# A change to a kernel

A Trainium2 kernel in raw Bass. Each change is traced through the code before it is run; then its result is given, and at the end why.

## The inputs

From the reference program:

~~~python
D_MODEL = 1024
BATCH = 1
SEQ = 512
DEPTH = 1
PLE_DIM = 256
D_FF = 2816
MLA_HEADS = 8
MLA_NOPE = 64
MLA_ROPE = 32
MLA_QK = MLA_NOPE + MLA_ROPE
MLA_V = 64
MLA_Q_RANK = 256
MLA_KV_RANK = 128
ROPE_THETA = 10000.0
DIFF_HEADS = 4
DIFF_QK = 64
DIFF_V = 2 * DIFF_QK
MIX_WIDTH = MLA_HEADS * MLA_V + DIFF_HEADS * DIFF_V
IN_SIZES = (MLA_Q_RANK, MLA_KV_RANK, MLA_ROPE,
            DIFF_HEADS * 2 * DIFF_QK, DIFF_HEADS * 2 * DIFF_QK, DIFF_HEADS * DIFF_V)
N_IN = sum(IN_SIZES)
IN_OFFSETS = [int(v) for v in np.cumsum(IN_SIZES)[:-1]]
Q_BLOCK = 128
EPS = 1e-6
CHUNK = 64
N_META = 16
HEAD_DIM = 64
ROPE_DIM = HEAD_DIM // 4
ROPE_THETA_2 = 500000.0
SB_HEADS = 8
DSA_HEADS = 8
KV_LATENT = 128
NOPE_DIM = HEAD_DIM - ROPE_DIM
IDX_HEADS = 8
IDX_DIM = 64
TOPK_MAX = 256
N_GROUPS = 4
EXP_PER_GROUP = 8
N_EXPERTS = N_GROUPS * EXP_PER_GROUP
TOP_E = 2
D_EXPERT = 512
EXPERT_BLOCK = 128
NORM_EPS = 1e-6
SB_W = SB_HEADS * HEAD_DIM
DSA_W = DSA_HEADS * HEAD_DIM
def setup_inputs(seed=0):
    out = dict(first_inputs(seed))
    for name, value in second_inputs(seed + 1).items():
        if name != "x":
            out[name + "_2"] = value
    return out
def setup_inputs(seed=0):
    import zlib
    import numpy as np
    out = dict(_drawn_inputs(seed))
    spreads = {}
    factors = {'g_ffn1': 2.9,
     'g_q_lat': 8.0,
     'g_kv_lat': 4.904,
     'g_mla_q': 8.0,
     'g_mla_k': 7.337,
     'g_diff_q': 3.609,
     'g_diff_k': 3.032,
     'g_diff_sub': 3.057,
     'g_ffn2': 3.96,
     'g_ple_in': 6.951,
     'b_ple_gate': 6.067,
     'g_ple_out': 3.373,
     'norm_mix_g_2': 3.454,
     'b_group_2': 48.168,
     'b_router_2': 41.064,
     'norm_final_g_2': 8.1,
     'norm_ffn_g_2': 8.0}
    for name, (base, spread) in spreads.items():
        noise = np.random.default_rng([zlib.crc32(name.encode()), seed]).standard_normal(out[name].shape)
        drawn = base * np.exp(spread * noise) if base else spread * noise
        out[name] = __import__('jax').numpy.asarray(drawn.astype(out[name].dtype))
    for name, factor in factors.items():
        out[name] = (out[name] * factor).astype(out[name].dtype)
    return out
~~~

## The kernel

This version passes the check below. Parts that the changes do not touch are left out, as marked.

~~~python
from contextlib import ExitStack
import numpy as np
import concourse.bass as bass
from concourse import mybir
from concourse.bass import ds
F32 = mybir.dt.float32
I32 = mybir.dt.int32
U32 = mybir.dt.uint32
ALU = mybir.AluOpType
ACT = mybir.ActivationFunctionType
AX = mybir.AxisListType.X
P = 128
D = 1024
MLA_STAGE = 1
PROJ2_STAGE = 0
KD = D // P
S1 = 512
# ... lines 18 to 23 left out
NT = len(OUT_TILES)
# ... lines 25 to 33 left out
EXPERTS, GROUPS, PER_GROUP, DE = 32, 4, 8, 512
ROWS = P // 2
BASE = EXPERTS // 2
SPILL = (2 * S1 - EXPERTS) // ROWS
PAIRS = BASE + SPILL
# ... lines 39 to 41 left out
    def psum(self, PS, bank, lo=0, hi=P):
# ... lines 43 to 49 left out
    def matmul(self, nc, PS, bank, lhsT, rhs, start, stop, lo=0, m=P):
        for c in range(self.cuts):
            last = nc.tensor.matmul(PS[lo:lo + m, bank + c, 0:self.n], lhsT,
                                    rhs[:, c * self.n:(c + 1) * self.n], start=start, stop=stop)
        return last
# ... lines 55 to 59 left out
    def after(self, k=1):
# ... lines 61 to 81 left out
GAINS = (("g_ffn1", 8), ("g_mix", 8), ("g_ffn2", 8), ("g_ple_in", 8), ("b_ple_gate", 8), ("g_ple_out", 8),
         ("norm_mix_g_2", 8), ("norm_ffn_g_2", 8), ("g_q_lat", 2), ("g_kv_lat", 1), ("g_diff_sub", 1), ("g_diff_q", 1), ("g_diff_k", 1),
         ("mla_q_nope", 1), ("mla_q_rope", 1), ("mla_k_nope", 1), ("mla_k_rope", 1),
         ("router_bias", 36), ("lambda_q1", 64), ("lambda_k1", 64), ("lambda_q2", 64), ("lambda_k2", 64))
def gain_columns(inputs):
# ... lines 87 to 95 left out
    got["router_bias"] = np.tile(bias[None], (P, 1))
# ... lines 97 to 148 left out
def program(nc, I, out, dbg=None, stop=99):
    ctx = ExitStack()
    with ctx:
        HT0, XN0, WS0, CONST0 = 0, 4224, 8448, 14592
        WORK0, WORDS = 16512, 53200
        M = ctx.enter_context(nc.sbuf_tensor("M", [P, WORDS], F32))
        PS = ctx.enter_context(nc.psum_tensor("PS", [P, 8, 512], F32))
        def at(off, *shape, rows=(0, P), dt=None):
            size = int(np.prod(shape))
            assert off + size <= WORDS, (off, size)
            ap = M[rows[0]:rows[1], off:off + size]
            if dt is not None:
                ap = ap.bitcast(dt)
            if len(shape) == 2:
                return ap.rearrange("p (a b) -> p a b", b=shape[1])
            if len(shape) == 3:
                return ap.rearrange("p (a b c) -> p a b c", b=shape[1], c=shape[2])
            return ap
        hT = at(HT0, KD, S2)
        h1 = hT[:, :, META:S2]
        xnT = at(XN0, KD, S2)
# ... lines 170 to 172 left out
        cursor = [CONST0]
# ... lines 174 to 177 left out
        C = {n: const(w) for n, w in SHAPE_CONSTS}
        SHAPE_COLS, GAIN0 = cursor[0] - CONST0, cursor[0]
# ... lines 180 to 196 left out
        def wcols(name, lo, n):
            w = I[name]
            return w.rearrange("(a p) n -> p a n", p=P)[:, :, lo:lo + n] if isinstance(lo, int) \
                else w.rearrange("(a p) n -> p a n", p=P)[:, :, ds(lo, n)]
        def bc(ap, n):
            return ap.unsqueeze(len(ap.shape)).to_broadcast(list(ap.shape) + [n])
        def over(ap, a):
            return ap.unsqueeze(1).to_broadcast([ap.shape[0], a, ap.shape[1]])
        def sems(*names):
            return [sem(n) for n in names]
        tp_ready, tp_free, gains_in = sems("tp_ready", "tp_free", "gains_in")
# ... lines 208 to 215 left out
        def after(e, s, k=1):
# ... lines 217 to 227 left out
        def norm_front_act(act, src, squares, ready, lo=0):
# ... lines 229 to 231 left out
        def norm_front_pool(pool, squares):
            base = count("pool", sq_ready)
            after("pool", sq_ready, KD)
            for a in range(1, FOLDED):
                pool.wait_ge(sq_ready, base + a + 1)
# ... lines 237 to 244 left out
        def raw_tile_pe(pe, which, bank, w, first=0, last_row=KD):
# ... lines 246 to 260 left out
        def keep_busy(products, bank):
            for _ in range(products):
                nc.tensor.matmul(PS[:, bank, :], ident, at(CONST0, 4 * P), start=True, stop=True)
        def norm_pe(pe, G, squares, raw=None):
            pe.wait_ge(sq_ready, after("pe", sq_ready, KD))
            G.matmul(nc, PS, 6, ones, squares[:, KD - 1, :], False, True).then_inc(ss_ready, 1)
            if raw is None:
                keep_busy(3, 3)
            else:
                raw_tile_pe(pe, *raw)
        def norm_act(act, G, src, squares=None, row_done=None):
# ... lines 272 to 275 left out
            nc.scalar.activation(G.row(lnv[:, 0:G.T]), G.psum(PS, 6), ACT.Ln, bias=eps_col, scale=1.0 / D)
# ... lines 277 to 294 left out
        def gate_weights_sp(sp):
            ring = rings["sp"]
            for n in range(1, KD):
                s, ready, use = ring.chunk()
                sp.wait_ge(w_used[s], use)
                sp.dma_start(slot(s, 0, KD, P), wcols("w_ple_gate", n * P, P)).then_inc(w_ready[s], 16)
                if n == 3:
                    sp.dma_start(RAW_MIX2_W, w2cols(OFF["qb"], P)).then_inc(raw_in, 16)
        def gate_tiles_pe(pe, tiles_done):
            ring, base = rings["pe"], count("pe", acc_free)
            for n in range(1, KD):
                s, ready, use = ring.chunk()
                pe.wait_ge(w_ready[s], ready)
                pe.wait_ge(acc_free, base + n + 1)
# ... lines 309 to 364 left out
        prow, pT, WP = at(XN0, 4, 256), at(XN0 + 1024, 2, S1), at(XN0 + 2048, 2, D)
# ... lines 366 to 369 left out
        def ple_rows_sp(sp):
            sp.wait_ge(block_done, 2 * 14 * FPAIRS)
            sp.dma_start(prow, I["p"][0].rearrange("(t p) d -> p t d", p=P)).then_inc(pload, 16)
            sp.dma_start(WP, I["w_ple_proj"].rearrange("(a p) n -> p a n", p=P)).then_inc(pload, 16)
# ... lines 374 to 393 left out
        def ple_rows_act(act):
# ... lines 395 to 402 left out
            nc.scalar.activation(lnv[:, 0:S1], PS[:, PBANK, :], ACT.Ln, bias=eps_col, scale=1.0 / D)
# ... lines 404 to 420 left out
        def ffn_first_sp(sp, gate, up):
            for m in range(3):
                sp.dma_start(raw(m), wcols((gate, up)[m % 2], m // 2 * 2 * P, 2 * P)).then_inc(wf_ready[m], 16)
        def ffn_sp(sp, gate, up, down):
# ... lines 425 to 428 left out
            for m in range(3, MATS):
# ... lines 430 to 436 left out
                if m < 2 * FPAIRS:
                    sp.dma_start(raw(m), wcols((gate, up)[m % 2], m // 2 * 2 * P, 2 * P)).then_inc(wf_ready[m % 3], 16)
                else:
                    j, q = DOWN_CHUNKS[m - 2 * FPAIRS]
                    lo, n = DOWN_PARTS[q]
                    rows = I[down].rearrange("(a p) n -> p a n", p=P)[:, 2 * lo:2 * (lo + n), 2 * P * j:2 * P * (j + 1)]
# ... lines 443 to 446 left out
            sp.dma_start(RAW_FFN_W, wcols(("w_in", "w_ple_gate")[rnd], 0, P)).then_inc(raw_in, 16)
# ... lines 448 to 571 left out
            nc.vector.tensor_tensor(wsum(m, "S1"), A(1, 0), A(1, 1), ALU.add).then_inc(weights_summed, 1)
# ... lines 573 to 692 left out
        xrow = at(WORK0, 4, D)
        X_BANKS, X_LAG, X_IN = 4, 3, (32, 16)
        def load_sp(sp):
            sp.dma_start(ident, I["shape_consts"][:, 0:P]).then_inc(x_in[0], 16)
            for half in range(2):
                cols = slice(half * D // 2, (half + 1) * D // 2)
                sp.dma_start(xrow[:, :, cols], I["x"][0].rearrange("(t p) d -> p t d", p=P)[:, :, cols]
                             ).then_inc(x_in[half], 16)
            sp.dma_start(at(GAIN0, GAIN_COLS), I["gain_columns"]).then_inc(gains_in, 16)
            ffn_first_sp(sp, "w_ffn1_gate", "w_ffn1_up")
            sp.dma_start(at(CONST0 + P, SHAPE_COLS - P), I["shape_consts"][:, P:SHAPE_COLS]).then_inc(consts_in, 16)
            sp.dma_start(hT[:, :, 0:META], I["meta_columns"]).then_inc(consts_in, 16)
        def load_pe(pe):
# ... lines 706 to 722 left out
            keep_busy(4, 7)
# ... lines 724 to 728 left out
        def load_dve(dve):
# ... lines 730 to 734 left out
            dve.wait_ge(gains_in, 16)
# ... lines 736 to 741 left out
        SQ, RS = at(WORK0 + 19456, 4, S1), at(WORK0 + 21504, 4, S1)
# ... lines 743 to 746 left out
        WQ, WKV = at(WORK0 + 27648, 2, 768), at(WORK0 + 29184, D)
# ... lines 748 to 824 left out
                            last = nc.tensor.matmul(PS[:, bank, :], WQ[:, a, job["lo"]:job["lo"] + P], qlat[:, a, :],
                                                    start=a == 0, stop=a == 1)
                    else:
                        last = nc.tensor.matmul(PS[:, bank, :], WKV[:, job["lo"]:job["lo"] + P], kvlat, start=True,
                                                stop=True)
# ... lines 830 to 896 left out
        def proj1_act(act):
# ... lines 898 to 923 left out
            def roots(r):
# ... lines 925 to 936 left out
                for k in range(2):
                    rs = RS[:, 2 * (r % 2) + k, :]
                    nc.scalar.activation(rs, rs, ACT.Exp, scale=-0.5).then_inc(j_rs, 1)
# ... lines 940 to 1022 left out
        def proj1_sp(sp):
            ring = rings["sp"]
            w_in = I["w_in"].rearrange("(a p) n -> p a n", p=P)
# ... lines 1026 to 1029 left out
            sp.dma_start(WQ, I["w_q_up"].rearrange("(a p) n -> p a n", p=P)).then_inc(wqkv_in, 16)
            sp.dma_start(WKV, I["w_kv_up"]).then_inc(wqkv_in, 16)
            sp.dma_start(dist, I["c_dist"]).then_inc(tables_in, 16)
            sp.dma_start(cos1, I["c_cos1"]).then_inc(tables_in, 16)
            sp.dma_start(sin1, I["c_sin1"]).then_inc(tables_in, 16)
# ... lines 1035 to 1062 left out
        def mla_heads_pe(pe):
# ... lines 1064 to 1073 left out
            def turn(n):
                bank = slot_free(MSLOT["p", n])
                pe.wait_ge(p_ready, n + 1)
                for t in range(4):
                    last = nc.tensor.transpose(PS[:, bank, t * P:(t + 1) * P], PM1[:, n % 3, t * P:(t + 1) * P], ident)
                last.then_inc(pt_ready, 1)
# ... lines 1080 to 1103 left out
            for n in range(32):
                turn(n)
# ... lines 1106 to 1127 left out
        def mla_heads_dve(dve):
# ... lines 1129 to 1132 left out
            def turned(what, dest, source):
                dve.wait_ge(pt_ready, MSLOT[what] + 1)
                nc.vector.tensor_copy(dest, source).then_inc(pt_copied, 1)
# ... lines 1136 to 1138 left out
            def out_columns(j):
                turned(("o", j), RECM[:, j % 2, :], PS[:, 3 + MSLOT["o", j] % 3, :])
# ... lines 1141 to 1148 left out
            for n in range(32):
# ... lines 1150 to 1152 left out
                turned(("p", n), PTM[:, n % 3, :], PS[:, 3 + MSLOT["p", n] % 3, :])
# ... lines 1154 to 1166 left out
        def diff_heads_pe(pe):
# ... lines 1168 to 1179 left out
            def turn(n):
                bank = slot_free(DSLOT["p", n])
                pe.wait_ge(d_c, n + 1)
                for t in range(4):
                    last = nc.tensor.transpose(PS[:, bank, t * P:(t + 1) * P], XD[:, 2 * (n % 3), t * P:(t + 1) * P],
                                               ident)
                last.then_inc(d_pt, 1)
# ... lines 1187 to 1205 left out
            for n in range(16):
                if n + 2 < 16:
                    scores(n + 2)
                turn(n)
# ... lines 1210 to 1215 left out
        def diff_heads_act(act):
# ... lines 1217 to 1222 left out
            def turned(what, dest, source):
                act.wait_ge(d_pt, DSLOT[what] + 1)
                nc.scalar.activation(dest, source, ACT.Copy).then_inc(d_copied, 1)
            def out_columns(j):
                turned(("o", j), mixT[:, 4:8, j * P:(j + 1) * P],
                       PS[:, 4 + DSLOT["o", j] % 2, :].rearrange("p (i q) -> p i q", i=4))
            exponentials(0)
            for n in range(16):
                if n + 1 < 16:
                    exponentials(n + 1)
                turned(("p", n), PTD[:, n % 3, :], PS[:, 4 + DSLOT["p", n] % 2, :])
# ... lines 1234 to 1294 left out
        def out_weights_sp(sp):
            ring = rings["sp"]
            for j in range(DPAIRS):
                s, ready, use = ring.chunk()
                sp.wait_ge(w_used[s], use)
                sp.dma_start(slot(s, 0, KD, 2 * P), wcols("w_out", 2 * P * j, 2 * P)).then_inc(w_ready[s], 16)
# ... lines 1301 to 1452 left out
        def ple_sp(sp):
            gate_weights_sp(sp)
            sp.dma_start(cos2, I["c_cos2"]).then_inc(tables_in, 16)
            sp.dma_start(sin2, I["c_sin2"]).then_inc(tables_in, 16)
# ... lines 1457 to 1512 left out
        MB = at(WORK0 + 18400, 4, S2)
        YA, YB = at(WORK0 + 21040, 4, S2), at(WORK0 + 23152, 4, S2)
        cidk = at(WORK0 + 25264, S2)
        SCR = WORK0 + 25792
        R1, R2, R3 = at(SCR, 2, S2), at(SCR + 1056, 2, S2), at(SCR + 2112, 2, S2)
        KIW, KRW, CKVW = at(SCR + 3168, KD, P), at(SCR + 4192, KD, P), at(SCR + 5216, KD, P)
# ... lines 1519 to 1525 stand in the diff
        c_out, r_x, r_rot, r_out, v2_ready, v2_free = sems("c_out", "r_x", "r_rot", "r_out", "v2_ready", "v2_free")
        ck_ready, ck_out = sems("ck_ready", "ck_out", )
        b_ready, b_free = sems("b_ready", "b_free")
        credits += [(c_out, 2), (r_out, 2), (v2_free, 2), (b_free, 2)]
        W2 = I["w_in_2"].rearrange("(a p) n -> p a n", p=P)
        def w2cols(lo, n):
            return W2[:, :, lo:lo + n]
        def proj2_sp(sp):
# ... lines 1534 to 1545 left out
            sp.dma_start(WUK.rearrange("p (h d) -> p h d", h=8)[:, :, 16:64],
                         I["w_uk_2"].rearrange("h c d -> c h d")).then_inc(small_in, 16)
            sp.dma_start(WUV.rearrange("p (h d) -> p h d", h=8),
                         I["w_uv_2"].rearrange("h c d -> c h d")).then_inc(small_in, 16)
            sp.dma_start(cidk, I["c_cidk"]).then_inc(small_in, 16)
# ... lines 1551 to 1736 left out
        def rope2_dve(dve, k, wait, dest, G=G2, lo=0):
# ... lines 1738 to 1871 left out
        def stick_pe(pe):
# ... lines 1873 to 1964 left out
            for u in range(STEPS):
                if u == 0:
                    keep_busy(1, 7)
                later(u)
                if u == 0:
                    keep_busy(1, 7)
# ... lines 1971 to 2127 left out
        def dsa_pe(pe):
# ... lines 2129 to 2152 left out
            def turn(n):
                j, h = E_UNITS[n]
                bank = slot_free(SLOT["p", n])
                pe.wait_ge(e_p, n + 1)
                for t in range(unit_keys(n)):
                    lo = META + P * t
                    last = nc.tensor.transpose(PS[:, bank, t * P:(t + 1) * P], PX[j % 2][:, h, lo:lo + P], ident)
                last.then_inc(e_pt, 1)
# ... lines 2161 to 2192 left out
            keep_busy(1, 7)
            for n, (j, h) in enumerate(E_UNITS):
# ... lines 2195 to 2197 left out
                turn(n)
                if n == 0:
                    keep_busy(1, 7)
# ... lines 2201 to 2228 left out
        def dsa_dve(dve):
# ... lines 2230 to 2239 left out
            def turned(what, dest, source):
                dve.wait_ge(e_pt, SLOT[what] + 1)
                nc.vector.tensor_copy(dest, source).then_inc(e_copied, 1)
# ... lines 2243 to 2245 left out
            def out_columns(j):
                turned(("o", j), OS[:, j % 2, :], PS[:, slot_bank(SLOT["o", j]), :])
# ... lines 2248 to 2255 left out
            for n, (j, h) in enumerate(E_UNITS):
# ... lines 2257 to 2261 left out
                turned(("p", n), PTX[:, n % 3, 0:w], PS[:, bank, 0:w])
# ... lines 2263 to 2266 left out
                if h == 7:
                    bank = slot_bank(SLOT["m", j])
                    turned(("m", j), MT[:, j % 2, 0:P], PS[:, bank, 0:P])
# ... lines 2270 to 2314 left out
        def gates_sp(sp):
# ... lines 2316 to 2319 left out
            for n, (i, side) in enumerate(UNITS):
# ... lines 2321 to 2326 left out
                sp.dma_start(slot(s, 2048, 4, 2 * P), wcols(("w_up_a_2", "w_up_b_2")[side], 2 * P * i, 2 * P)
# ... lines 2328 to 2411 left out
        def gates_dve(dve):
# ... lines 2413 to 2454 left out
            def z(n, mt, part):
                lo = META + HN2 * part
                return ZT[:, 2 * UNITS[n][0] + mt, lo:lo + HN2]
            for n, (i, side) in enumerate(UNITS):
# ... lines 2459 to 2516 left out
                sig(3)
                dve.drain()
                gated(0, 1, 3, GU2[:, 1, :])
                if n == READY:
                    weight_sums(n + 1, "g")
                weight_sums(n + 1, "u")
# ... lines 2523 to 2545 stand in the diff
                    last = nc.tensor.transpose(PS[:, 2 + 2 * (t % 2) + a // 4, (a % 4) * P:(a % 4) * P + P],
                                               HN[:, t, a * P:(a + 1) * P], ident)
                    if a % 4 == 3:
                        last.then_inc(ut_ready, 1)
            def logits(t):
# ... lines 2551 to 2565 stand in the diff
            nc.scalar.preload_act_table_set(LN)
            act.wait_ge(ss_set, 1)
            act.dma_start(u_dram[S1:S1 + 1, :], CMP[0:1, 0:D]).then_inc(u_stored, 16)
            def store(t):
                act.wait_ge(un_ready, t + 1)
                act.dma_start(u_dram[P * t:P * t + P, :], UN[t]).then_inc(u_stored, 16)
            for n, (t, half) in enumerate(HN_JOBS):
# ... lines 2573 to 2581 stand in the diff
                nc.scalar.activation(C5["rs"][:, t:t + 1], C5["ss"][:, t:t + 1], ACT.Ln, bias=eps_col, scale=1.0 / D)
                act.drain()
                nc.scalar.activation(C5["rs"][:, t:t + 1], C5["rs"][:, t:t + 1], ACT.Exp, scale=-0.5).then_inc(rs5, 1)
                if t < NT - 1:
                    nc.scalar.preload_act_table_set(LN)
            store(NT - 1)
        def out_dve(dve, choose):
            nc.vector.memset(CMP[:, 0:D], 0.0)
            dve.drain().then_inc(ss_set, 1)
            dve.wait_ge(rw_in, 48)
            nc.vector.tensor_tensor(RW, RW, bc(g["norm_ffn_g_2"], 36), ALU.mult)
            dve.drain()
            def turned(t):
                for c in range(2):
                    dve.wait_ge(ut_ready, 2 * t + c + 1)
                    nc.vector.tensor_copy(UT[:, 4 * c:4 * c + 4, P * t:P * t + P],
                                          PS[:, 2 + 2 * (t % 2) + c, :].rearrange("p (a n) -> p a n", n=P)).then_inc(ut_out, 1)
            def normed(t):
                dve.wait_ge(rs5, t + 1)
# ... lines 2601 to 2616 stand in the diff
            pool.drain().then_inc(zeroed, 1)
            proj2_pool(pool)
            stick_pool(pool)
            dsa_pool(pool); stage(pool, "pool"); stage(pool, "pool")
        def mix2_pe(pe):
            norm_pe(pe, G2, SQ_PLE, (RAW_MIX2, 0, RAW_MIX2_W, 2)); proj2_pe(pe)
            stick_pe(pe)
# ... lines 2624 to 2632 left out
        def mix2_dve(dve):
            norm_dve(dve, G2, hT, g["norm_mix_g_2"])
            raw_scaled_dve(dve, RAW_MIX2, 0, R1[:, 0, META:S2], META)
            selection = Selection(dve)
            proj2_dve(dve, selection)
            stick_dve(dve, selection)
            dsa_dve(dve)
            gates_dve(dve); stage(dve, "dve")
            out_dve(dve, lambda lo, n: choose_dve(dve, lo, n)); stage(dve, "dve")
# ... lines 2642 to 2655 stand in the diff
        AH = at(RG0 + 3700, 2, NT * PAIRS)
        sc0 = [WORK0 + 34976]
        def small(*shape, dt=None):
            n = int(np.prod(shape))
            sc0[0] += n
            assert sc0[0] <= WORDS
            return at(sc0[0] - n, *shape, dt=dt)
        LG, LG2 = small(NT, 40), small(NT, 40)
# ... lines 2664 to 2666 left out
        T96, E12 = at(RG0 + 4096, 2, NT, 32), at(RG0 + 4416, 2, NT, 32)
        T48, ES, EARLIER = T96[:, 0], at(RG0 + 4736, NT + 1, 32), at(RG0 + 5120, 2 * NT, 32)
        NOV = small(32)
        BE = [small(32), small(32)]
        C5 = {n: small(NT) for n in ("gsum", "ex", "den", "ga1", "ga2", "ss", "rs")}
        C10 = {n: small(2 * NT) for n in ("rank", "pair", "half", "ob", "q", "in", "eid", "step", "last", "top")}
        LAST_PAIR = small(1)
        STEP64 = small(8)
# ... lines 2675 to 2684 stand in the diff
        routing_given, routing_made, rows_named = sems("routing_given", "routing_made", "rows_named")
        last_added, = sems("last_added")
        last_gates, LAST_GATES_MADE = raw_done, RAWS + 1
        w1_in = [sem(f"w1_in{c}") for c in range(2)]
        w3_in0, w3_in1, w2_in0, w2_in1 = sems("w3_in0", "w3_in1", "w2_in0", "w2_in1")
        w2_in = (w2_in0, w2_in1)
        w3_in = (w3_in0, w3_in1)
# ... lines 2692 to 2698 left out
        spare_in, SPARE_IN0 = masks_in, 16 * 6
        U_STORED = 16 * (NT + 1)
        ZERO = at(WORK0 + 35328, D // 4)
        def zero_rows_pool(pool):
            nc.gpsimd.memset(ZERO, 0.0)
            pool.drain()
            pool.dma_start(y_dram.rearrange("(c r) (k d) -> (r k) c d", r=32, k=4),
                           ZERO.unsqueeze(1).to_broadcast([P, 2 * S1 // 32, D // 4])).then_inc(y_st, 16)
            pool.wait_ge(y_st, 16)
        def route_sp(sp):
            sp.wait_ge(stage_done, WORKERS * (PROJ2_STAGE + 3))
            sp.dma_start(GROW, I["norm_ffn_g_2"].to_broadcast([P, D])).then_inc(rw_in, 16)
            sp.dma_start(RW[:, :, 32:36], wcols("w_group_2", 0, 4)).then_inc(rw_in, 16)
            sp.dma_start(RW[:, :, 0:32], wcols("w_router_2", 0, 32)).then_inc(rw_in, 16)
        def route_act(act):
            act.wait_ge(choice_in, 1)
            nc.scalar.activation(GE, GE, ACT.Exp).then_inc(choice_out, 1)
            act.wait_ge(choice_in, 2)
            nc.scalar.activation(C5["ex"], C5["ex"], ACT.Exp).then_inc(choice_out, 1)
        def transpose_rows(pe, gathered):
            pe.wait_ge(g_in, gathered)
            for a in range(KD):
                last = nc.tensor.transpose(PS[:, a // 4, (a % 4) * P:(a % 4) * P + P],
# ... lines 2722 to 2728 stand in the diff
            nc.tensor.matmul(PS[:, 0, 0:wide], C["before"], columns, start=True, stop=False)
            for k in range(1, NT + 1):
                last = nc.tensor.matmul(PS[:, 0, 32 * k:wide], ones, columns[:, 0:wide - 32 * k], start=False, stop=k == NT)
            last.then_inc(routing_made, 1)
            keep_busy(6, 7)
            for j in range(2):
# ... lines 2735 to 2740 left out
            keep_busy(5, 7)
            transpose_rows(pe, 16)
        def choose_dve(dve, lo, n):
            tiles = slice(lo, lo + n)
            def then(ins):
                dve.drain()
                return ins
            tt, stt = nc.vector.tensor_tensor, nc.vector.scalar_tensor_tensor
            def by_eight(ap):
                return ap.rearrange("p t (g e) -> p (t g) e", e=8)
            def flat(ap):
                return ap.rearrange("p t g -> p (t g)")
# ... lines 2753 to 2759 stand in the diff
                values, dest = by_eight(logits[:, tiles, :]), by_eight(CHOICE[:, j, tiles, :])
                best, place = flat(BEST[:, j, tiles, :]), flat(PLACE[:, j, tiles, :])
                then(nc.vector.reduce_max(best, values, axis=AX))
                then(tt(dest, values, bc(best, 8), ALU.is_equal))
                then(tt(dest, dest, order, ALU.mult))
                then(nc.vector.reduce_max(place, dest, axis=AX))
                then(tt(dest, dest, bc(place, 8), ALU.is_equal))
                if j == 0:
                    then(stt(by_eight(LG2[:, tiles, :]), dest, -BIG, values, ALU.mult, ALU.add))
            for j in range(2):
                ins = tt(E12[:, j, tiles, :].rearrange("p t (g e) -> p t g e", g=4),
                         CHOICE[:, 0, tiles, 32:36].unsqueeze(3).to_broadcast([P, n, 4, 8]),
                         CHOICE[:, j, tiles, 0:32].rearrange("p t (g e) -> p t g e", g=4), ALU.mult)
            then(ins)
            ins = tt(ES[:, tiles, :], E12[:, 0, tiles, :], E12[:, 1, tiles, :], ALU.add)
            if lo + n == NT:
                ins.then_inc(routing_given, 1)
        def route_dve(dve):
            def then(ins):
                dve.drain()
                return ins
# ... lines 2781 to 2787 stand in the diff
                return column.rearrange("p (j t) -> p j t", j=2)
            flat96 = T96.rearrange("p j t e -> p (j t) e")
            counted = float(8 * 8 + 8)
            then(tt(BY_GROUP, PLACE[:, :, :, 0:4], by_choice_group, ALU.mult))
            then(nc.vector.reduce_sum(by_choice(C10["eid"]), BY_GROUP, axis=AX))
            then(stt(by_choice(C10["eid"]), PLACE[:, 0, :, 4].unsqueeze(1).to_broadcast([P, 2, NT]), -8.0,
                     by_choice(C10["eid"]), ALU.mult, ALU.subtract))
            ts_(C10["half"], C10["eid"], float(BASE) - counted, float(ROWS), ALU.is_ge, ALU.mult)
            then(ts_(C10["eid"], C10["eid"], counted, None, ALU.add))
            then(stt(C10["pair"], C10["half"], -float(BASE) / ROWS, C10["eid"], ALU.mult, ALU.add))
            ts_(C10["step"], C10["pair"], -1.0, float(BASE - 1), ALU.mult, ALU.add)
# ... lines 2799 to 2803 left out
            tt(T96, E12, PS[:, 0, 0:32 * NT].rearrange("p (t e) -> p t e", t=NT).unsqueeze(1).to_broadcast([P, 2, NT, 32]),
# ... lines 2805 to 2812 left out
            stt(C10["in"], C10["q"], -float(ROWS), C10["rank"], ALU.mult, ALU.add)
            stt(C10["half"], C10["q"], 0.0, C10["half"], ALU.is_equal, ALU.mult)
# ... lines 2815 to 2818 left out
            then(stt(C10["ob"], C10["q"], 0.0, C10["ob"], ALU.is_gt, ALU.mult))
# ... lines 2820 to 2826 left out
            tt(GE, LG[:, :, 32:36], bc(BEST[:, 0, :, 4], 4), ALU.subtract).then_inc(choice_in, 1)
            then(tt(BY_GROUP, BEST[:, :, :, 0:4], by_choice_group, ALU.mult))
            then(nc.vector.reduce_sum(by_choice(C10["top"]), BY_GROUP, axis=AX))
            then(tt(C5["ex"], C10["top"][:, NT:2 * NT], C10["top"][:, 0:NT], ALU.subtract)).then_inc(choice_in, 1)
            dve.wait_ge(choice_out, 1)
            then(nc.vector.reduce_sum(C5["gsum"], GE, axis=AX))
            nc.vector.reciprocal(C5["gsum"], C5["gsum"])
            dve.wait_ge(choice_out, 2)
            then(ts_(C5["den"], C5["ex"], 1.0, None, ALU.add))
# ... lines 2836 to 2838 left out
            stt(BT, PS[:, 2, 0:PAIRS], 2.0 * S1, SECOND, ALU.add, ALU.add).then_inc(rows_named, 1)
# ... lines 2840 to 2846 left out
            then(nc.vector.reciprocal(C5["den"], C5["den"]))
            then(tt(C5["ga1"], C5["gsum"], C5["den"], ALU.mult))
            tt(C5["ga2"], C5["ga1"], C5["ex"], ALU.mult)
            cmp3 = CMP[:, 384:384 + 32 * SPILL].rearrange("p (b e) -> p b e", e=32)
            ts_(PAIRS_F[:, 0:1], ends[:, 31:32], float(BASE), None, ALU.add)
# ... lines 2852 to 2854 left out
            for k in range(2):
                nc.vector.memset(EBF[:, k, 0:1], float(BASE - 1 + BASE * k))
# ... lines 2857 to 2860 left out
            for j in range(2):
                stt(C10["last"][:, NT * j:NT * j + NT], C10["pair"][:, NT * j:NT * j + NT], LAST_PAIR, C5[f"ga{j + 1}"],
                    ALU.is_equal, ALU.mult)
            dve.drain()
        def pairs_of(eng):
            return eng.value_load(PAIRS_I[0:1, 0:1], min_val=BASE, max_val=PAIRS)
        AHEAD = BASE - 2
        def experts_sp(sp):
            def up_part(dest, e, part):
                tiles = slice(part * KD // 2, (part + 1) * KD // 2)
                sp.dma_start(dest, expert("w3_2", e, KD)[:, tiles, :]).then_inc(w3_in[part], 16)
            def spare_part(n, e, part):
                tiles = slice(part * KD // 2, (part + 1) * KD // 2)
                sp.dma_start(SPARE[n], expert("w3_2", e, KD)[:, tiles, :]).then_inc(spare_in, 16)
            def up_weights(experts, of=(0, 1)):
                for part in range(2):
                    for k in of:
                        up_part(W3B[k][:, part * KD // 2:(part + 1) * KD // 2, :], experts[k], part)
            def down_weights(experts):
                for part in range(2):
                    for k in range(2):
                        sp.dma_start(W2B[k][:, 2 * part:2 * part + 2, :],
                                     expert("w2_2", experts[k], 4)[:, 2 * part:2 * part + 2, :]).then_inc(w2_in[part], 16)
            def gate_weights(c, experts, of=(0, 1)):
                for k in of:
                    sp.dma_start(W1B[c][k], expert("w1_2", experts[k], KD)).then_inc(w1_in[c], 16)
            def others(i, experts):
                sp.wait_ge(h_done, i)
                up_weights(experts)
                sp.wait_ge(y_done, i)
                down_weights(experts)
            def pair(i, c):
                sp.wait_ge(h_one, i)
                gate_weights(c, (i + 1, i + (BASE + 1)))
# ... lines 2895 to 2917 stand in the diff
            with sp.Fori(1, AHEAD // 2 - 1) as i:
                pair(i * 2 + 1, 0)
                pair(i * 2 + 2, 1)
            pair(AHEAD - 1, 0)
            others(AHEAD, (AHEAD, AHEAD + BASE))
            last = sp.value_load(PAIRS_I[0:1, 1:2], min_val=1, max_val=SPILL + 1)
            with sp.Fori(0, last) as i:
                experts = [sp.value_load(EBI[0:1, k, ds(i, 1)], min_val=0, max_val=EXPERTS - 1) for k in range(2)]
                sp.wait_ge(h_one, i + (BASE - 1))
                gate_weights(0, experts)
                others(i + (BASE - 1), experts)
        def expert(name, e, tiles):
            w = I[name][e:e + 1] if isinstance(e, int) else I[name][ds(e, 1)]
            return w.rearrange("o (p a) n -> p (o a) n", p=P)
        credits += [(x_tp, 1), (h_mul, 1), (y_cp, 1)]
        def gather_rows(pool, b):
            nc.gpsimd.tensor_copy(IDX, BT[:, b:b + 1] if isinstance(b, int) else BT[:, ds(b, 1)])
            pool.drain()
            nc.gpsimd.indirect_dma_start(
                out=XG, out_offset=None, in_=u_dram,
                in_offset=bass.IndirectOffsetOnAxis(ap=IDX.bitcast(U32), axis=0),
                bounds_check=S1 - 1, oob_is_err=False).then_inc(g_in, 16)
        def scatter_rows(pool, b):
            nc.gpsimd.tensor_copy(IDY, YT[:, ds(b, 1)])
            pool.drain()
            nc.gpsimd.indirect_dma_start(
                out=y_dram, out_offset=bass.IndirectOffsetOnAxis(ap=IDY.bitcast(U32), axis=0), in_=YO, in_offset=None,
# ... lines 2945 to 2949 left out
        def experts_pool(pool):
# ... lines 2951 to 2959 left out
            pool.wait_ge(y_cp, rest + (BASE - 1))
            scatter_rows(pool, rest + (BASE - 3))
            pool.wait_ge(y_st, rest * 16 + 16 * (BASE - 1))
            pool.sem_inc(rows_stored, 1)
        LAST_BANKS = (0, 2, 5, 0)
        def experts_pe(pe):
            def both(bank, wide, weights, a, start, stop):
                for k in range(2):
                    last = nc.tensor.matmul(PS[ROWS * k:ROWS * k + ROWS, bank, :],
                                            wide[:, a * P + ROWS * k:a * P + ROWS * k + ROWS], weights(k),
                                            start=start, stop=stop)
                return last
# ... lines 2972 to 2978 stand in the diff
                pe.wait_ge(w1_in[c], loaded)
                for a in range(KD):
                    last = both(2, XT_, lambda k: W1B[c][k][:, a, :], a, a == 0, a == KD - 1)
                last.then_inc(h_one, 1)
                for a in range(KD):
                    if a % (KD // 2) == 0:
                        pe.wait_ge(w3_in[a * 2 // KD], i * 32 + 32)
                    last = both(3, XT_, lambda k: third(k, a), a, a == 0, a == KD - 1)
                last.then_inc(h_done, 1)
            def w2(i):
# ... lines 2989 to 2995 left out
                for a in range(4):
                    if a % 2 == 0:
                        pe.wait_ge(w2_in[a // 2], i * 32 + 32)
                    for half in range(2):
                        last = both(5 + half, HTT, lambda k: W2B[k][:, a, 512 * half:512 * half + 512], a,
                                    a == 0, a == 3)
# ... lines 3002 to 3008 stand in the diff
            with pe.Fori(1, AHEAD // 2) as i:
                for c in range(2):
                    w1_w3(i * 2 + c, c, i * 32 + 32)
                    transpose_rows(pe, i * 32 + (16 * c + 32))
                    w2(i * 2 + c)
            rest = pe.value_load(PAIRS_I[0:1, 1:2], min_val=1, max_val=SPILL + 1)
# ... lines 3015 to 3020 left out
            for t in range(NT):
                for j in range(2):
                    last = nc.tensor.matmul(PS[:, 7, P * t:P * t + P], LAST_SLOTS[2 * t + j], ident, start=j == 0, stop=j == 1)
# ... lines 3024 to 3028 left out
            for t in range(NT):
                if t > 2:
                    pe.wait_ge(hsum, t - 2)
                for half in range(2):
                    last = nc.tensor.matmul(PS[:, LAST_BANKS[t] + half, :], LAST_GATES[:, P * t:P * t + P],
                                            YO[:, 512 * half:512 * half + 512], start=True, stop=True)
                last.then_inc(last_added, 1)
        def experts_act(act):
            nc.scalar.preload_act_table_set(SILU)
            pairs = pairs_of(act)
            def rows_out():
                nc.scalar.activation(YO.rearrange("p (c n) -> p c n", c=2), PS[:, 5:7, :], ACT.Copy).then_inc(y_cp, 1)
# ... lines 3041 to 3050 left out
        def experts_dve(dve):
# ... lines 3052 to 3058 left out
            def turned(i):
                dve.wait_ge(h_tp, i + 1)
                nc.vector.tensor_copy(HTT, PS[:, 4, :]).then_inc(h_cp, 1)
            rows_in(1)
            with dve.Fori(0, pairs_of(dve) - 1) as i:
                hidden(i)
                rows_in(i + 2)
                turned(i)
            dve_last = pairs_of(dve) - 1
            for t in range(NT):
                for j in range(2):
                    n = NT * j + t
                    ins = nc.vector.tensor_scalar(LAST_SLOTS[2 * t + j], C["iota"], C10["in"][:, n:n + 1],
                                                  C10["last"][:, n:n + 1], ALU.is_equal, ALU.mult)
            ins.then_inc(routing_given, 1)
            dve.wait_ge(routing_made, 3)
            nc.vector.tensor_copy(LAST_GATES, PS[:, 7, :]).then_inc(last_gates, 1)
            hidden(dve_last)
            turned(dve_last)
        def final_dve(dve):
            def normed(t):
                if t == 0:
                    dve.wait_ge(gains_in, 32)
                dve.wait_ge(frs, FRS0 + t + 1)
                nc.vector.scalar_tensor_tensor(CG[t][:, 0, :], HN[:, t, :], C5["rs"][:, t:t + 1], GFIN,
                                               ALU.mult, ALU.mult).then_inc(fout, 1)
            def weighted(t):
                dve.wait_ge(comb_in[t], COMB_IN[t])
                for j in range(2):
                    nc.vector.scalar_tensor_tensor(HN[:, t, :], CG[t][:, j, :], C5[f"ga{j + 1}"][:, t:t + 1],
# ... lines 3089 to 3104 left out
        def final_act(act):
            nc.scalar.preload_act_table_set(LN_EXP)
            for t in range(NT):
                act.wait_ge(hsum, t + 1)
                nc.scalar.activation(JUNK, HN[:, t, :], ACT.Square, accum_out=C5["ss"][:, t:t + 1])
                act.drain()
                nc.scalar.activation(C5["rs"][:, t:t + 1], C5["ss"][:, t:t + 1], ACT.Ln, bias=eps_col, scale=1.0 / D)
                act.drain()
                nc.scalar.activation(C5["rs"][:, t:t + 1], C5["rs"][:, t:t + 1], ACT.Exp, scale=-0.5).then_inc(frs, 1)
        OUT_DMAS = NT
        COMB_IN = (X_IN[0] + 16, X_IN[1] + 16, 16, 16)
        def moe_sp(sp):
            route_sp(sp)
            experts_sp(sp)
            sp.wait_ge(rows_stored, ROWS_STORED)
# ... lines 3120 to 3125 stand in the diff
                    sp.dma_start(out[0, P * t:P * t + P, :], CG[t][:, 0, :]).then_inc(out_done, 16)
        def moe_pool(pool):
            first_rows_pool(pool); stage(pool, "pool")
            experts_pool(pool)
            if dbg is not None: stage(pool, "pool")
        def moe_pe(pe):
            route_pe(pe); stage(pe, "pe")
# ... lines 3133 to 3170 left out
        def _(act):
            load_act(act)
            if stop > 1:
                norm_act(act, G1, h1)
                act.wait_ge(gains_in, 16)
# ... lines 3176 to 3196 left out
        def _(sp):
            for s, n in credits:
                sp.sem_inc(s, n)
# ... lines 3200 to 3212 left out
def kernel(**inputs):
# ... lines 3214 to 3217 left out
    I = {n: nc.dram_tensor(n, a.shape, F32, kind="ExternalInput").ap() for n, a in arrays.items()}
    out = nc.dram_tensor("out", (1, S1, D), F32, kind="ExternalOutput").ap()
    program(nc, I, out)
# ... lines 3221 to 3235 left out
~~~

## The check

Each version is built for the chip and then run in the instruction-level simulator with its race detector on. The run must end, and the outputs must be finite and agree with the reference within bounds. A version can fail by a data race, a semaphore race, a deadlock, NaN or inf, wrong values, a read of memory that it has not written, or a refusal by the build. The simulator fills memory that was never written with NaN and refuses most reads of bytes that still belong to an earlier tile.

## Change 1, to the kernel above

~~~diff
--- before.py
+++ after.py
@@ -1519,7 +1519,7 @@
         WUK, WUV = at(SCR + 6304, 4 * P), at(SCR + 6816, S1)
         WIT = at(SCR + 7536, S2)[0:8]
         ZT = at(WORK0 + 1056, KD, S2)
-        WO = at(WORK0 + 5280, KD, D)
+        WO = [at(WORK0 + lo, KD, D // 2) for lo in (9376, 5280)]
         HN = at(WORK0 + 14496, NT, D)
         OFF = dict(qa=0, ka=512, va=1024, qb=1536, ckv=2048, krope=2176, qi=2192, ki=2704, wi=2768, ga=2776, gb=3800)
         small_in, zeroed = sems("small_in", "zeroed")
@@ -2523,23 +2523,25 @@
                 dve.drain()
         wo_in, hn_ready, hn_free = sems("wo_in", "hn_ready", "hn_free")
         credits += [(hn_free, 2)]
-        HN_JOBS = [(t, half) for t in range(NT) for half in range(2)]
+        HN_JOBS = [(t, half) for half in range(2) for t in range(NT)]
         rw_in, ss_set, rs5, un_ready, u_stored = sems("rw_in", "ss_set", "rs5", "un_ready", "u_stored")
         ut_ready, ut_out, lg_ready = sems("ut_ready", "ut_out", "lg_ready")
         def out_pe(pe):
             def rows(n, t, half):
                 lo = OUT_TILES[t][0]
                 for a in range(KD):
-                    if half == 1 and t > 0 and a == KD // 2:
+                    if half == 1 and t > 0 and a == 2:
+                        turn(t - 1)
+                    if half == 1 and t > 0 and a == KD - 2:
                         logits(t - 1)
-                    nc.tensor.matmul(PS[:, n % 2, :], ZT[:, a, lo:lo + P], WO[:, a, 512 * half:512 * half + 512],
+                    nc.tensor.matmul(PS[:, n % 2, :], ZT[:, a, lo:lo + P], WO[half][:, a, :],
                                      start=a == 0, stop=False)
                 for a in range(4):
                     last = nc.tensor.matmul(PS[:, n % 2, a * P:a * P + P], hT[:, 4 * half + a, lo:lo + P], ident,
                                             start=False, stop=a == 3)
                 last.then_inc(hn_ready, 1)
             def turn(t):
-                pe.wait_ge(hn_free, 2 + 2 * t + 2)
+                pe.wait_ge(hn_free, 2 + NT + t + 1)
                 if t >= 2:
                     pe.wait_ge(ut_out, 2 * (t - 1))
                 for a in range(KD):
@@ -2551,15 +2553,13 @@
                 for a in range(KD):
                     if a % 4 == 0:
                         pe.wait_ge(ut_out, 2 * t + a // 4 + 1)
-                    last = nc.tensor.matmul(PS[:, 6, 36 * t:36 * t + 36], UT[:, a, P * t:P * t + P], RW[:, a, :],
+                    last = nc.tensor.matmul(PS[:, 6 + t // 2, 36 * t:36 * t + 36], UT[:, a, P * t:P * t + P], RW[:, a, :],
                                             start=a == 0, stop=a == KD - 1)
                 last.then_inc(lg_ready, 1)
-            pe.wait_ge(wo_in, 16)
+            pe.wait_ge(wo_in, 32)
             for n, (t, half) in enumerate(HN_JOBS):
                 pe.wait_ge(hn_free, n + 1)
                 rows(n, t, half)
-                if half == 0 and t >= 1:
-                    turn(t - 1)
             turn(NT - 1)
             logits(NT - 1)
         def out_act(act):
@@ -2573,9 +2573,9 @@
                 act.wait_ge(hn_ready, n + 1)
                 nc.scalar.activation(HN[:, t, 512 * half:512 * half + 512], PS[:, n % 2, :], ACT.Copy).then_inc(hn_free, 1)
                 if half == 0:
-                    if t > 0:
-                        store(t - 1)
                     continue
+                if t > 0:
+                    store(t - 1)
                 act.drain()
                 nc.scalar.activation(UN[t], HN[:, t, :], ACT.Square, accum_out=C5["ss"][:, t:t + 1])
                 act.drain()
@@ -2601,16 +2601,17 @@
                 nc.vector.scalar_tensor_tensor(UN[t], HN[:, t, :], C5["rs"][:, t:t + 1], GROW,
                                                ALU.mult, ALU.mult).then_inc(un_ready, 1)
             for t in range(NT - 1):
+                turned(t)
                 normed(t)
-                turned(t)
-            choose(0, NT - 1)
+            choose(0, NT - 2)
             turned(NT - 1)
             normed(NT - 1)
         def mix2_sp(sp):
             proj2_sp(sp)
             gates_sp(sp)
             sp.wait_ge(e_av, NT)
-            sp.dma_start(WO, I["w_o_2"].rearrange("(a p) n -> p a n", p=P)).then_inc(wo_in, 16)
+            for half in range(2):
+                sp.dma_start(WO[half], wcols("w_o_2", 512 * half, 512)).then_inc(wo_in, 16)
         def mix2_pool(pool):
             for t in (KRW, WUK):
                 nc.gpsimd.memset(t, 0.0)
@@ -2642,14 +2643,15 @@
         RG0 = WS0
         XT_, HH, HTT = at(RG0, D), at(RG0 + 1024, S1), at(RG0 + 1536, S1)
         SG2, GROW = at(RG0 + 2048, S1), at(RG0 + 5120, D)
-        XG, YO = at(HT0, D), at(HT0 + 1024, D)
+        XG, YO = at(HT0 + 2112, D), at(HT0 + 3136, D)
         UT = at(XN0, KD, S1)
-        W1B = [[at(WORK0 + 18592 + 4096 * k, KD, DE) for k in range(2)], [at(XN0, KD, DE), at(WORK0 + 8192, KD, DE)]]
+        W1B = [[at(WORK0 + 18592 + 4096 * k, KD, DE) for k in range(2)], [at(XN0, KD, DE), at(WORK0 + 9376, KD, DE)]]
         W3B = [at(WORK0 + 26784 + 4096 * k, KD, DE) for k in range(2)]
         W2B = [at(WORK0 + 4096 * k, 4, D) for k in range(2)]
-        SPARE = [at(WORK0 + 12288, 4, DE), at(HT0 + 2048, 4, DE), at(RG0 + 2560, 4, DE)]
+        SPARE = [(at(WORK0 + 8192, 2, DE), at(WORK0 + 13472, 2, DE)), at(HT0, 4, DE), at(RG0 + 2560, 4, DE)]
+        SPARE_ROWS, SPARE_ROW = at(RG0 + 4608, 3, DE), at(CONST0 + 4 * P, 1, DE)
         UN = [at(RG0, D), at(RG0 + 1024, D), at(WORK0, D), at(WORK0 + 13472, D)]
-        JUNK = at(HT0, D)
+        JUNK = XG
         RW = at(RG0 + 2048, KD, 36)
         BH = at(RG0, 2, NT * P)
         CMP = at(RG0 + 2400, 1280)
@@ -2675,10 +2677,10 @@
         BT, YT, SECOND = small(PAIRS, dt=I32), small(PAIRS, dt=I32), small(PAIRS)
         EBF, EBI, PAIRS_F, PAIRS_I = small(2, SPILL + 1), small(2, SPILL + 1, dt=I32), small(2), small(2, dt=I32)
         IDX, IDY = small(1, dt=I32), small(1, dt=I32)
-        CG = [at(base + 2 * D * n, 2, D) for base in (XN0, WORK0 + 8192) for n in range(2)]
-        GFIN = GROW
-        LAST_SLOTS = [at(HT0 + 2048 + P * n, P) for n in range(2 * NT)]
-        LAST_GATES = at(HT0 + 3072, S1)
+        CG = [at(base + 2 * D * n, 2, D) for base in (XN0, WORK0 + 9376) for n in range(2)]
+        GFIN = at(WORK0 + 8192, D)
+        LAST_SLOTS = [at(HT0 + P * n, P) for n in range(2 * NT)]
+        LAST_GATES = at(HT0 + 1024, S1)
         u_dram = nc.dram_tensor("u_rows", (S1 + 1, D), F32, kind="Internal").ap()
         y_dram = nc.dram_tensor("expert_rows", (2 * S1, D), F32, kind="Internal").ap()
         choice_in, choice_out = sems("choice_in", "choice_out")
@@ -2722,7 +2724,7 @@
                                            XG.rearrange("t (p c) -> t c p", c=KD)[:, a, :], ident)
             last.then_inc(x_tp, 1)
         def route_pe(pe):
-            keep_busy(6, 7)
+            keep_busy(6, 5)
             pe.wait_ge(routing_given, 1)
             columns = ES.rearrange("p t e -> p (t e)")
             wide = 32 * (NT + 1)
@@ -2753,7 +2755,7 @@
             nc.vector.memset(LG[:, tiles, 36:40], -BIG)
             dve.wait_ge(lg_ready, lo + n)
             for t in range(lo, lo + n):
-                ins = stt(LG[:, t, 0:36], PS[:, 6, 36 * t:36 * t + 36], C5["rs"][:, t:t + 1], g["router_bias"], ALU.mult, ALU.add)
+                ins = stt(LG[:, t, 0:36], PS[:, 6 + t // 2, 36 * t:36 * t + 36], C5["rs"][:, t:t + 1], g["router_bias"], ALU.mult, ALU.add)
             then(ins)
             order = over(C["g8"], 5 * n)
             for j, logits in enumerate((LG, LG2)):
@@ -2781,7 +2783,7 @@
             tt, ts_, stt = nc.vector.tensor_tensor, nc.vector.tensor_scalar, nc.vector.scalar_tensor_tensor
             nc.vector.memset(ES[:, NT, :], 0.0)
             ts_(STEP64, C["iota"][:, 1:9], float(ROWS), None, ALU.mult)
-            choose_dve(dve, NT - 1, 1)
+            choose_dve(dve, NT - 2, 2)
             group = CHOICE[:, 0, :, 32:36]
             by_choice_group = group.unsqueeze(1).to_broadcast([P, 2, NT, 4])
             def by_choice(column):
@@ -2895,23 +2897,25 @@
                 others(i, (i, i + BASE))
             gate_weights(0, (0, BASE))
             up_weights((0, BASE))
+            sp.wait_ge(hn_free, 2 + NT)
+            gate_weights(1, (1, BASE + 1), of=(1,))
+            spare_part(1, BASE + 1, 0)
             sp.wait_ge(stage_done, WORKERS * (PROJ2_STAGE + 4))
             gate_weights(1, (1, BASE + 1), of=(0,))
             sp.wait_ge(u_stored, U_STORED)
             down_weights((0, BASE))
             sp.wait_ge(g_in, 16)
-            sp.dma_start(GFIN, I["norm_final_g_2"].rearrange("(o n) -> o n", o=1).to_broadcast([P, D])).then_inc(gains_in, 16)
-            gate_weights(1, (1, BASE + 1), of=(1,))
-            spare_part(0, 1, 0)
-            spare_part(1, BASE + 1, 0)
+            for piece in range(2):
+                sp.dma_start(SPARE[0][piece], expert("w3_2", 1, KD)[:, 2 * piece:2 * piece + 2, :]).then_inc(spare_in, 16)
             sp.wait_ge(stage_done, WORKERS * (PROJ2_STAGE + 5))
             spare_part(2, 1, 1)
+            sp.dma_start(SPARE_ROWS, expert("w3_2", BASE + 1, KD)[:, 4:7, :]).then_inc(spare_in, 16)
+            sp.dma_start(SPARE_ROW, expert("w3_2", BASE + 1, KD)[:, 7:8, :]).then_inc(spare_in, 16)
             sp.wait_ge(h_one, 1)
             gate_weights(0, (2, BASE + 2))
             sp.wait_ge(h_done, 1)
-            sp.sem_inc(w3_in[0], 32)
-            sp.sem_inc(w3_in[1], 16)
-            up_part(W3B[1][:, KD // 2:KD, :], BASE + 1, 1)
+            for part in range(2):
+                sp.sem_inc(w3_in[part], 32)
             sp.wait_ge(y_done, 1)
             down_weights((1, BASE + 1))
             pair(2, 1)
@@ -2972,7 +2976,11 @@
             def up_rows(k, a):
                 return W3B[k][:, a, :]
             def spare_rows(k, a):
-                return SPARE[k][:, a, :] if a < KD // 2 else SPARE[2][:, a - KD // 2, :] if k == 0 else W3B[1][:, a, :]
+                if a < KD // 2:
+                    return SPARE[1][:, a, :] if k else SPARE[0][a // 2][:, a % 2, :]
+                if k == 0:
+                    return SPARE[2][:, a - KD // 2, :]
+                return SPARE_ROWS[:, a - KD // 2, :] if a < KD - 1 else SPARE_ROW[:, 0, :]
             def w1_w3(i, c, loaded, third=up_rows):
                 pe.wait_ge(x_cp, i + 1)
                 pe.wait_ge(h_mul, i + 1)
@@ -3002,7 +3010,7 @@
                 last.then_inc(y_done, 1)
             for c in range(2):
                 if c:
-                    pe.wait_ge(spare_in, SPARE_IN0 + 48)
+                    pe.wait_ge(spare_in, SPARE_IN0 + 96)
                 w1_w3(c, c, 32, spare_rows if c else up_rows)
                 transpose_rows(pe, 16 * c + 32)
                 w2(c)
@@ -3120,6 +3128,7 @@
             by_choice = y_dram.rearrange("(j t) d -> t j d", j=2)
             for t in range(NT):
                 sp.dma_start(CG[t], by_choice[P * t:P * t + P]).then_inc(comb_in[t], 16)
+            sp.dma_start(GFIN, I["norm_final_g_2"].rearrange("(o n) -> o n", o=1).to_broadcast([P, D])).then_inc(gains_in, 16)
             for t in range(NT):
                 sp.wait_ge(fout, FOUT0 + t + 1)
                 if out is not None:
~~~

### Trace

1. Hunks in order.
   - `WO` becomes two half matrices: W+9376..13472 for half 0 and W+5280..9376 for half 1, W being WORK0.
   - `HN_JOBS` runs half-major. `turn` moves inside `rows`, `logits` goes there from `a == KD // 2` to `a == KD - 2`, and `turn` waits on `hn_free` 2+NT+t+1.
   - Logits go to bank 6+t//2. `wo_in` is waited to 32.
   - `out_act` stores after the half 1 copy. DVE runs `turned` before `normed` and `choose(0, 2)`.
   - `mix2_sp` issues two WO DMAs.
   - `XG`, `YO`, `JUNK`, `W1B[1][1]`, `SPARE`, `SPARE_ROWS`, `SPARE_ROW`, `CG`, `GFIN`, `LAST_SLOTS` and `LAST_GATES` move.
   - `route_pe` warms bank 5. `choose_dve` reads the new bank, and the route call covers tiles 2 and 3.
   - `experts_sp` reorders loads, and `w3_in` gets 32 by `sem_inc` on both parts. `spare_rows` indexes three kinds of buffer; `spare_in` is waited to +96.
   - The `GFIN` DMA moves to the end.

2. WO. Each half is 8*512 = 4096 words. Together they fill W+5280..13472, the old WO. ZT ends at W+5280 and UN[3] starts at W+13472. Both DMAs increment by 16 and the wait is the full 32, so both have landed (Trainium skill, "DMA: Bandwidth & Descriptors": only the full count means landed). `WO[half][:, a, :]` is 512 wide, and `wcols` takes columns 512*half onward. The values match.

3. Does the half-major order keep HN complete before transposing? Credits give `hn_free`=2 and job n's copy makes it n+3. Job 4 is (t=0, half 1), making 7. `turn(0)` in job 5 waits 2+4+0+1 = 7. `turn(2)` in job 7 waits 9, the job 6 copy. `turn(3)` waits 10, the job 7 copy. Each lies one job behind, and half 0 was copied earlier.

4. Can the new order deadlock?
   - Job 5 on PE: `turn(0)` needs the job 4 copy, which ACT makes on `hn_ready` 5, already posted. `logits(0)` at a=6 waits `ut_out` 1 and 2. DVE now runs `turned(0)` before `normed(0)`, so only `ut_ready` 1 and 2 are needed.
   - ACT after copying job 5 does `store(0)`, waiting `un_ready` 1. `normed(0)` needs `rs5` 1, made after the job 4 copy.
   - Job 7: `turn(2)` needs `hn_free` 9 and `ut_out` 2. `logits(2)` needs `ut_out` 5 and 6, from `turned(2)` after `normed(1)`, which needs `rs5` 2, made in job 5.
   - Last: `store(2)` needs `normed(2)` with `rs5` 3 from job 6. Then `choose(0, 2)` waits `lg_ready` 2, `turned(3)` waits `ut_ready` 8, and `normed(3)` waits `rs5` 4.
   Every wait points backward.

5. PSUM. Jobs use banks 0 and 1, and job n waits `hn_free` n+1, which is job n-2's copy. Transposes use banks 2..5; `turn(2)` reuses 2 and 3 after `ut_out` 2, and `turn(3)` reuses 4 and 5 after 4. Interleaving them in an open group touches other banks, so the group's has_written bits stay. In bank 6, the start of `logits(1)` clears bits only, after `logits(0)` is complete. Could DVE read bank 6 under a PE write? `choose(0, 2)` waits `lg_ready` 2, and later logits go to bank 7, so no collision.

6. Bank 7 in routing. `choose_dve(dve, NT - 2, 2)` reads bank 7 after `lg_ready` 4. The first warm-up now writes bank 5, whose reader `turned(3)` finished before `logits(3)` passed `ut_out` 8. The next warm-up into bank 7 follows `routing_given` 1, posted by the ES add, which comes after the bank 7 reads and drains. Whether a line left out after `out_pe` warms bank 7 is not printed. The two calls still cover all tiles, and the second posts `routing_given` since 2+2 = NT.

7. Early loads while the out stage runs. `sp.wait_ge(hn_free, 2 + NT)` is 6, reached by the fourth copy, so jobs 0..3 have finished. `W1B[1][1]` at W+9376..13472 is exactly WO[0], dead then. SPARE[1] at HT0..2048 lies in hT columns 0..3 (0..2112), read as the residual only for half 0. Half 1 reads columns 4..7 from 2112. Neither write meets a live read.

8. Other moves.
   - XG is HT0+2112..3136 and YO 3136..4160, inside hT's upper half, clear of SPARE[1]. Rows a gather skips keep finite hT data, as every hT column was written.
   - SPARE[0] pieces are W+8192..9216 and W+13472..14496. The first is above W2B's end at 8192 and in dead WO[1]; the second is UN[3], whose store is covered by the `u_stored` wait before it. HN starts at 14496.
   - `LAST_SLOTS` at HT0..1024 and `LAST_GATES` at 1024..1536 overlay SPARE[1]. PE reads that in pair 1; DVE writes slots after its loop of at least 15 pairs, which passed pair 1's `hidden`.
   - JUNK is XG, written only in `final_act`, after the gathered rows are used.

9. SPARE_ROWS is RG0+4608..6144, ending at 14592 = CONST0. It overlays E12's tail, ES, EARLIER and GROW. Its DMA follows the stage +5 wait; GROW's last read is `normed(3)` and the routing tensors are finished by that stage. SPARE_ROW is CONST0+512..1024. Readers after routing include ident (first 128 columns), `C["iota"]` and `eps_col`. Does it overwrite iota? The widths in `SHAPE_CONSTS` are left out, so this cannot be settled here; no printed line puts a live constant there.

10. Counts. `spare_in` gains SPARE[1] 16, pieces 32, SPARE[2] 16, rows 16 and row 16 = 96, matching the wait. `w1_in[1]` still gets 16+16 = 32. `w3_in` on both parts is 32 by DMA, then 64 by `sem_inc` after `h_done` 1; pair 1 waits 1*32+32 = 64. Pair 0's waits on 32 precede `h_done` 1, so they are ordered with the increment.

11. `spare_rows`: k=1 reads SPARE[1] for a 0..3, SPARE_ROWS 0..2 for 4..6 and SPARE_ROW for 7. k=0 reads pieces a//2 at a%2, then SPARE[2] 0..3. The DMAs carry experts BASE+1 and 1 with those same tiles. Every piece has a writer.

12. The end. CG's second base covers W+9376..13472, below HN. GFIN at W+8192..9216 touches no CG, and SPARE[0][0] there is long read. Its DMA brings `gains_in` to 32, which `normed(0)` waits for, and it is issued before the first `fout` wait, so it cannot block. The CG loads wait for `rows_stored`, DVE's reads of them for `comb_in`, and the output DMAs for `fout`.

13. Forecast: a pass. The riskiest printed new access is the early write over WO[0] and hT's lower half, closed by `sp.wait_ge(hn_free, 2 + NT)`. The residual doubt is SPARE_ROW over constants whose layout is left out, and any unseen bank 7 warm-up.

Verdict before the run: it passes the check (chance of passing: 85 in 100).

### Result

The version passed the check. It also gave the right result on a Trainium2 chip.

## Why change 1 passed

A near version failed with a data race:

~~~text
PsumBankConflict: PSUM bank conflict (core 0): DVE READ(PS) and the earlier PE WRITE(PS) both use PSUM bank 6, partitions 0-31, and nothing orders them: the earlier instruction is PE instruction #4109 and engine DVE is only synchronized with PE instructions through #4098.
Prior Instruction I-6179 :  PE Matmult out=[dt.float32@PS_set+3144:[[4096, 128], [1, 36]]] in=[dt.float32@M_set+10712:[[53200, 128], [1, 36]], dt.float32@M_set+7552:[[53200, 128], [1, 128]]] start_tensor_calc=False stop_tensor_calc=False tile_size=(128, 128) tile_position=(0, 0) 
[cut]
~~~

From that version to this one:

~~~diff
--- before.py
+++ after.py
@@ -2554,5 +2554,5 @@
                     if a % 4 == 0:
                         pe.wait_ge(ut_out, 2 * t + a // 4 + 1)
-                    last = nc.tensor.matmul(PS[:, 6, 36 * t:36 * t + 36], UT[:, a, P * t:P * t + P], RW[:, a, :],
+                    last = nc.tensor.matmul(PS[:, 6 + t // 2, 36 * t:36 * t + 36], UT[:, a, P * t:P * t + P], RW[:, a, :],
                                             start=a == 0, stop=a == KD - 1)
                 last.then_inc(lg_ready, 1)
@@ -2725,5 +2725,5 @@
             last.then_inc(x_tp, 1)
         def route_pe(pe):
-            keep_busy(6, 7)
+            keep_busy(6, 5)
             pe.wait_ge(routing_given, 1)
             columns = ES.rearrange("p t e -> p (t e)")
@@ -2756,5 +2756,5 @@
             dve.wait_ge(lg_ready, lo + n)
             for t in range(lo, lo + n):
-                ins = stt(LG[:, t, 0:36], PS[:, 6, 36 * t:36 * t + 36], C5["rs"][:, t:t + 1], g["router_bias"], ALU.mult, ALU.add)
+                ins = stt(LG[:, t, 0:36], PS[:, 6 + t // 2, 36 * t:36 * t + 36], C5["rs"][:, t:t + 1], g["router_bias"], ALU.mult, ALU.add)
             then(ins)
             order = over(C["g8"], 5 * n)
~~~

The tightest place is the router logits' PSUM bank. DVE now runs `choose(0, NT - 2)`, which waits only for `lg_ready` 2, after `turned(2)` has posted `ut_out` 6. That lets PE run `logits(2)` while DVE reads logits 0 and 1, with nothing ordering the two. `PS[:, 6 + t // 2, ...]` puts `logits(2)` in bank 7, so the read of bank 6 meets no writer. `logits(3)` needs `ut_out` 7 and 8, posted after the choice.

The near version kept all four in bank 6. Its message names a PE write at PS+3144 = 6*512 + 72, so t = 2; operands M+10712 and M+7552 both give a = 6. The DVE read is likely the `stt` in `choose_dve`.

In the kernel before, `choose(0, NT - 1)` waited for `lg_ready` 3, and `logits(3)` needed the later `turned(NT - 1)`, so bank 6 was safe. The second choice now reads bank 7, so `keep_busy(6, 5)` moves the unguarded warm-up; bank 7 for it with the split was not run.

The deciding rule, from the PSUM skill page and the message: two engines may not use one bank and quadrant unordered, even at different columns.

The trace in hindsight. Step 5 decided it: "`choose(0, 2)` waits `lg_ready` 2, and later logits go to bank 7". The near version's message shows the conflict that this split prevents, although step 13 ranked another access as the riskiest. Step 6 closes the matching risk, the warm-up against the second choice.

Recounted: `hn_free` 7, 9 and 10, `spare_in` 96, `w3_in` 64, and 13056 + 1536 = 14592.

Step 9 left `SPARE_ROW` open because the constant widths are left out; the pass shows no harm from it, and likewise from the unseen bank 7 warm-up of steps 6 and 13. Step 8's claim on `JUNK` also rests partly on lines left out.

To carry over. When a change makes a consumer wait for fewer of the results sharing one PSUM bank, check whether the producer can already write the next result there. When results move to another bank, check that bank's warm-up matmuls against the new reads.
